# A change to a kernel

A Trainium2 kernel in raw Bass. Each change is traced through the code before it is run; then its result is given, and at the end why.

## The inputs

From the reference program:

~~~python
D_MODEL = 1024
BATCH = 1
SEQ = 512
DEPTH = 2
N_MEM = 256
A_HEADS = 8
A_HEAD_DIM = 64
A_WIDTH = A_HEADS * A_HEAD_DIM
KV_RANK = 128
IDX_HEADS = 8
IDX_DIM = 32
TOPK_MAX = 256
Q_BLOCK = 128
POOL_WINDOWS = (2, 4, 8, 16)
N_POOL_GROUPS = 4
POOL_GROUP = 64
POOL_WIDTH = N_POOL_GROUPS * POOL_GROUP
C_HEADS = 4
C_HEAD_DIM = 64
C_WIDTH = C_HEADS * C_HEAD_DIM
N_BRANCH = 3
REL_BUCKETS = 32
REL_MAX_DIST = 128
D_FF = 2816
EPS = 1e-6
NEG = -1e30
IN_SPLITS = (A_WIDTH, KV_RANK, IDX_HEADS * IDX_DIM, IDX_DIM, IDX_HEADS,
             POOL_WIDTH, C_WIDTH, N_BRANCH * D_MODEL)
IN_WIDTH = sum(IN_SPLITS)
kernel_name = "hybrid_dsa_pool_memattn_macaron"
_drawn_inputs = setup_inputs
def setup_inputs(seed: int = 0) -> dict:
    key = jax.random.key(seed)
    ks = jax.random.split(key, 24)
    f32 = jnp.float32
    L = DEPTH
    def nrm(k, shape, fan_in):
        return jax.random.normal(k, shape, f32) * fan_in ** -0.5
    def gain(k, shape):
        return 1.0 + 0.05 * jax.random.normal(k, shape, f32)
    return {
        "x": jax.random.normal(ks[0], (BATCH, SEQ, D_MODEL), f32),
        "mem": jax.random.normal(ks[1], (BATCH, N_MEM, D_MODEL), f32),
        "rel_bias": 0.5 * jax.random.normal(ks[2], (REL_BUCKETS, A_HEADS), f32),
        "ffn1_norm": gain(ks[3], (L, D_MODEL)),
        "ffn1_w_in": nrm(ks[4], (L, D_MODEL, 2 * D_FF), D_MODEL),
        "ffn1_w_out": nrm(ks[5], (L, D_FF, D_MODEL), D_FF),
        "mix_norm": gain(ks[6], (L, D_MODEL)),
        "w_in": nrm(ks[7], (L, D_MODEL, IN_WIDTH), D_MODEL),
        "kv_norm": gain(ks[8], (L, KV_RANK)),
        "w_uk": nrm(ks[9], (L, KV_RANK, A_HEADS, A_HEAD_DIM), KV_RANK),
        "w_uv": nrm(ks[10], (L, KV_RANK, A_HEADS, A_HEAD_DIM), KV_RANK),
        "w_pool": nrm(ks[11], (L, N_POOL_GROUPS, POOL_GROUP, POOL_GROUP), POOL_GROUP),
        "pool_scale": gain(ks[12], (L, POOL_WIDTH)),
        "mem_norm": gain(ks[13], (L, D_MODEL)),
        "w_mem_kv": nrm(ks[14], (L, D_MODEL, 2 * C_WIDTH), D_MODEL),
        "w_branch_a": nrm(ks[15], (L, A_WIDTH, D_MODEL), A_WIDTH),
        "w_branch_b": nrm(ks[16], (L, POOL_WIDTH, D_MODEL), POOL_WIDTH),
        "w_branch_c": nrm(ks[17], (L, C_WIDTH, D_MODEL), C_WIDTH),
        "w_out": nrm(ks[18], (L, D_MODEL, D_MODEL), D_MODEL),
        "ffn2_norm": gain(ks[19], (L, D_MODEL)),
        "ffn2_w_in": nrm(ks[20], (L, D_MODEL, 2 * D_FF), D_MODEL),
        "ffn2_w_out": nrm(ks[21], (L, D_FF, D_MODEL), D_FF),
        "final_norm": gain(ks[22], (D_MODEL,)),
    }
def setup_inputs(seed=0):
    import zlib
    import numpy as np
    out = dict(_drawn_inputs(seed))
    spreads = {}
    factors = {'kv_norm': 4.947, 'mem_norm': 8.0}
    for name, (base, spread) in spreads.items():
        noise = np.random.default_rng([zlib.crc32(name.encode()), seed]).standard_normal(out[name].shape)
        drawn = base * np.exp(spread * noise) if base else spread * noise
        out[name] = __import__('jax').numpy.asarray(drawn.astype(out[name].dtype))
    for name, factor in factors.items():
        out[name] = (out[name] * factor).astype(out[name].dtype)
    return out
~~~

## The kernel

This version passes the check below. Parts that the changes do not touch are left out, as marked.

~~~python
import math
from collections import namedtuple
from contextlib import ExitStack
import numpy as np
import concourse.bass as bass
from concourse import mybir
F32 = mybir.dt.float32
F32R = mybir.dt.float32r
ALU = mybir.AluOpType
ACT = mybir.ActivationFunctionType
AX = mybir.AxisListType
P = 128
D = 1024
T = 512
L = 2
M = 256
KD = D // P
QB = T // P
H = 8
# ... lines 20 to 35 left out
RAW_SLOTS, SPLIT_SLOTS, BANKS = 2, 4, 4
TH = T // 2
# ... lines 38 to 41 left out
def lay_pairs():
# ... lines 43 to 47 left out
    for pos, (kind, group, at) in enumerate(order):
# ... lines 49 to 52 left out
        unit += 2 * int(kind == "S")
    return flow, count["S"], count["7"], hid, unit
FLOW, N_S, N_K, N_HID, OUT_UNIT = lay_pairs()
OUT_CHUNK = OUT_UNIT
U_FFN = C_FFN = OUT_UNIT + KD
N_GROUP = {"A": 0, "B": 1}
assert N_K % 2 == 0 and U_FFN % 4 == 0
def pair_of(kind, group, at):
# ... lines 61 to 70 stand in the diff
SUMS_AT = {-1: (0,), 1: (1,), 2: (2, 3)}
SUMS_AT_LAUNCH = {1: (0, 1), 2: (2, 3)}
U_MEM, C_MEM = U_FFN, C_FFN
U_IN, C_IN = U_MEM + 4, C_MEM + 4
# ... lines 75 to 77 left out
U_WO, C_WO = U_BA + KD, C_BA + KD
# ... lines 79 to 108 left out
PAIRED = (2, 3)
STEPS = attention_steps()
SOFTMAX = [i for i, s in enumerate(STEPS) if s[0] in "AC"]
# ... lines 112 to 120 left out
    kind, i = slot
# ... lines 122 to 134 left out
    plan, at, scored = {}, 0, 0
    for s in slots:
        kind, i = s
# ... lines 138 to 164 left out
        for _, kind, n, _ in PLAN[slot]:
# ... lines 166 to 175 left out
S_INDEX = {u: n for n, u in enumerate(S_USES)}
# ... lines 177 to 207 left out
def trunk(nc, xT, memT, wA, wO, wC, wM, wR, par, const, hot, out, bias_once, bias_rows):
    ctx = ExitStack()
    with ctx:
        def sb(name, shape, dt=F32, scope=ctx):
            return scope.enter_context(nc.sbuf_tensor(name, shape, dt))
        def sem(name):
            return ctx.enter_context(nc.semaphore(name))
# ... lines 215 to 224 left out
        with ExitStack() as unrounded:
            wS = sb("wS", [P, SPLIT_SLOTS * 8 * P], F32, unrounded)
# ... lines 227 to 232 left out
        rms = sb("rms", [P, T])
        ssq = sb("ssq", [P, T])
        ta = sb("ta", [P, T])
# ... lines 236 to 238 left out
        sg = sb("sg", [P, 2, T])
# ... lines 240 to 244 left out
        with ExitStack() as ffn:
# ... lines 246 to 251 left out
            with ExitStack() as unrounded:
                sumS = sb("sumS", [P, KD, T], F32, unrounded)
            sumL = sb("sumL", [P, KD, T], F32R, ffn)
            with ExitStack() as within:
                keep = sb("keep", [P, 2, T], F32, within)
            ssqH, ssqL = sb("ssqH", [P, T], F32R, ffn), sb("ssqL", [P, T], F32R, ffn)
            mem_rms = sb("mem_rms", [P, M], F32, ffn)
        mem_piece = keep[:, :, :].rearrange("p a (b m) -> p (a b) m", m=M)
# ... lines 260 to 330 left out
        wH_flat, wL_flat = (t[:, :, :].rearrange("p s n -> p (s n)") for t in (wH, wL))
        def half_slot(t, n):
            return t[:, n * 4 * P:(n + 1) * 4 * P]
        def quarter(name):
            at = ("A11", "A12", "A21", "A22").index(name)
            return raw[:, at // 2, (at % 2) * 4 * P:(at % 2) * 4 * P + 4 * P]
        def weights_at(name, g):
            if name == "S3":
                return 4 if g % 2 == 0 else 7
            return {"A11": 0, "A12": 1, "S2": 2, "S1": 3, "A22": 5, "S4": 6}[name]
# ... lines 341 to 346 left out
        def ffn_at(l, f):
            return l * 2 + f
        def sums_at(l, f):
            return SUMS_AT if l or f else SUMS_AT_LAUNCH
        def k_at(l, f, p):
            return ffn_at(l, f) * N_K + p.n
        def s_at(l, f, p):
            return ffn_at(l, f) * N_S + p.n
        def hid_at(l, f, p):
            return ffn_at(l, f) * N_HID + p.hid
        def last_k(l, f):
            return ffn_at(l, f) * N_K + N_K - 1
        def hidden_row(p):
            if p.group == "C":
                hi, lo, n = (earlyH, earlyL, p.at) if p.at < 2 else (far4H, far4L, p.at - 2)
                return hi[:, n, :], lo[:, n, :]
# ... lines 363 to 372 stand in the diff
        def gain(at, k):
            return pr[:, bass.ds(at + k, 1)]
        bank = [ctx.enter_context(nc.psum_tensor(f"bank{i}", [P, 512], F32)) for i in range(BANKS - 2)]
        banks_two = ctx.enter_context(nc.psum_tensor("banks_two", [P, 2, 512], F32))
        bank += [banks_two[:, i, :] for i in range(2)]
        sbank = [ctx.enter_context(nc.psum_tensor(f"sbank{i}", [P, 512], F32)) for i in range(2)]
        tbank = ctx.enter_context(nc.psum_tensor("tbank", [P, 512], F32))
        obank = ctx.enter_context(nc.psum_tensor("obank", [P, 512], F32))
# ... lines 381 to 395 left out
        evacuated = sem("evacuated")
        quarter_landed = {n: sem("quarter_" + n) for n in ("A11", "A21", "A22", "A12")}
        pool_sum = sem("pool_sum")
        a22_copied = sem("a22_copied")
        vector_sum = sem("vector_sum")
        k_rounded = sem("k_rounded")
        late_rounded = sem("late_rounded")
        pool_low = sem("pool_low")
        vector_low = sem("vector_low")
        late_low = sem("late_low")
        product_done = sem("product_done")
        first_copied = sem("first_copied")
        mixed = sem("mixed")
        mixed_two = sem("mixed_two")
        crossed = sem("crossed")
        k_scaled = sem("k_scaled")
        k_sigmoid = sem("k_sigmoid")
# ... lines 413 to 418 stand in the diff
        mem_piece_landed = sem("mem_piece_landed")
        sum_row = sem("sum_row")
        token_sum = sem("token_sum")
# ... lines 422 to 425 left out
        gated = sem("gated")
        hidden_high = sem("hidden_high")
# ... lines 428 to 443 left out
        mem_squared = sem("mem_squared")
        mem_ssq = sem("mem_ssq")
        mem_normed = sem("mem_normed")
# ... lines 447 to 497 left out
        def slot_used(eng, l, f, p, name):
# ... lines 499 to 503 left out
            else:
                before = g - 2 if name == "S3" else g - 1
# ... lines 506 to 511 left out
        class Steps:
            def __init__(self, eng, s):
                self.eng, self.s, self.n = eng, s, 0
            def done(self, ins):
                self.n += 1
                ins.then_inc(self.s, 1)
# ... lines 518 to 526 left out
        def _(sp):
# ... lines 528 to 548 left out
            def layer(l):
# ... lines 550 to 557 left out
                def quarters_free(q, g):
                    if q == "A11":
                        sp.wait_ge(pool_low, pool_lows_to(g, "A11"))
                    elif q == "A12":
                        sp.wait_ge(pool_low, pool_lows_to(g, "A12"))
                        sp.wait_ge(vector_sum, 2 * g + 2)
                    elif q == "A21":
                        sp.wait_ge(pool_sum, 2 * g + 2)
                    else:
                        sp.wait_ge(pool_sum, 2 * g + 2)
                        sp.wait_ge(a22_copied, g + 1)
                def load_seven(f, p, src):
                    g = k_at(l, f, p)
                    for q in ("A11", "A12", "A21", "A22"):
                        s, half = int(q[1]) - 1, int(q[2]) - 1
                        if p.run == 0:
                            sp.wait_ge(split_done, l * UNITS + u_first[f] + p.unit - 2 + s + 1 + RAW_SLOTS)
                        else:
                            quarters_free(q, g - 1)
                        sp.dma_start(quarter(q), src(s)[:, half * 4 * P:half * 4 * P + 4 * P]
                                     ).then_inc(quarter_landed[q], 16)
                def load_mem_piece(group):
                    last = pair_of("K", group, 7)
# ... lines 581 to 586 stand in the diff
                    for p in FLOW:
                        if p.kind == "S":
                            for s in range(2):
                                if p.unit + s < RAW_SLOTS and f == 0:
                                    continue
                                sp.wait_ge(split_done, l * UNITS + unit + p.unit + s + 1)
                                sp.dma_start(raw[:, s, :], wA[l * 88 + 44 * f + 2 * p.at + s, :, :]
                                             ).then_inc(raw_landed[s], 16)
                        elif p.kind == "K":
                            if f == 0 and (p.group, p.at) == ("C", 4):
                                sp.wait_ge(product_done, 7 * k_at(l, f, pair_of("O", "B", 3)) + 7)
                                sp.dma_start(mem[:, :, :], memT).then_inc(mem_loaded, 16)
                            n = l * 88 + 44 * f + 2 * (GROUPS[p.group][0] + p.at)
                            load_seven(f, p, lambda s: wA[n + s, :, :])
                        else:
                            if f == 0 and (p.group, p.at) == ("A", 0):
                                sp.wait_ge(token_ready, 4 * ffn_at(l, f) + 4)
                                sp.dma_start(pr[:, :], par[l, :, :]).then_inc(par_loaded, 16)
# ... lines 605 to 613 left out
                with sp.Fori(0, 2) as j:
                    for i in range(12):
# ... lines 616 to 618 left out
                        if kind < 2:
                            src = wM[bass.ds(l * 48 + j * 8 + (24 + 2 * f + kind), 1), :, :]
                        else:
                            src = wR[bass.ds(l * 16 + j * 4 + f, 1), :, :]
# ... lines 623 to 637 left out
        def _(pool):
# ... lines 639 to 669 left out
            for l in range(L):
# ... lines 671 to 675 left out
                def k_weights(f, p):
                    g = k_at(l, f, p)
                    def low(name):
# ... lines 679 to 683 left out
                        pool.tensor_tensor(half_slot(wL_flat, n), full, half_slot(wH_flat, n).bitcast(F32),
                                           ALU.subtract).then_inc(pool_low, 1)
# ... lines 686 to 688 left out
                    pool.tensor_tensor(half_slot(wS, weights_at("S3", g)), quarter("A11"), quarter("A21"),
                                       ALU.subtract).then_inc(pool_sum, 1)
                    low("A11")
                    low("A12")
                    pool.wait_ge(quarter_landed["A22"], 16 * (g + 1))
                    slot_used(pool, l, f, p, "S1")
                    pool.tensor_tensor(half_slot(wS, weights_at("S1", g)), quarter("A21"), quarter("A22"),
                                       ALU.add).then_inc(pool_sum, 1)
                    low("S3")
                    low("S1")
                def couple_lows(f, p):
                    c, j = couple_at(ffn_at(l, f), p), p.at % 4
                    for i, r in enumerate((2 * j + 1, 2 * j)):
                        pool.wait_ge(couple_sum, 3 * c + 3)
# ... lines 703 to 708 stand in the diff
                            split_piece(l, nth, s, half)
                    for p in FLOW:
                        if p.kind == "S":
                            for u in (p.unit, p.unit + 1):
                                if f == 0 and u < FIRST_PIECES:
                                    continue
                                split(l, (u_first[f] + u) // RAW_SLOTS, l * UNITS + u_first[f] + u, u % SPLIT_SLOTS,
# ... lines 716 to 724 stand in the diff
                        split(l, (first + s) // RAW_SLOTS, l * UNITS + first + s, s, N_OUT * P)
                    units(first, KD, N_OUT * P, skip=1)
                ffn_units(0)
# ... lines 728 to 736 left out
            for k in LAST_BY_POOL:
                pool.tensor_tensor(gate_a[:, k, :], h[:, k, :], rms[:, :], ALU.mult).then_inc(out_ready_pool, 1)
        @block.tensor
        def _(pe):
# ... lines 741 to 809 left out
            for l in range(L):
                def ffn(f, u_from, ssq_count, norm_n):
# ... lines 812 to 821 left out
                    def standard(p):
# ... lines 823 to 829 left out
                        for i in range(2):
# ... lines 831 to 845 left out
                            exact(dst[:, :], u % SPLIT_SLOTS, [(k, k) for k in range(KD)], u0H, u0L,
                                  before=weights).then_inc(unit_used, 1)
# ... lines 848 to 850 left out
                    def product(dst, g, name, token, begin=False, end=False):
                        n = weights_at(name, g)
                        for k in range(4):
                            cols = slice((4 * n + k) * P, (4 * n + k) * P + P)
                            a, b = wH_flat[:, cols], wL_flat[:, cols]
                            hi, lo = token(k)
# ... lines 857 to 876 left out
                    def seven_products(p):
# ... lines 878 to 881 left out
                        if p.kind == "O" and p.at == 0:
                            pe.wait_ge(pair_done, k_at(l, f, pair_of("K", p.group, 7)) + 1)
# ... lines 884 to 887 left out
                        if p.run == 0:
                            pe.wait_ge(token_ready, 4 * ffn_at(l, f) + 4)
                        pe.wait_ge(vector_low, g + 1)
                        product(bank[1][:, high], g, "S2", lambda k: sum_of(p, k, 2), end=True)
                        bank_free(p, 3)
                        pe.wait_ge(pool_low, pool_lows_to(g, "S1"))
# ... lines 894 to 899 stand in the diff
                        product(bank[2][:, high], g, "S4", lambda k: row(p, 4 + k, 1), end=True)
                    def outs():
                        u, c = l * UNITS + unit + OUT_UNIT, l * CHUNKS + chunk + OUT_CHUNK
                        def rows(i, ks):
                            for k in ks:
                                p = pair_of("K", "C", k)
                                if i < 2:
                                    pe.wait_ge(pair_done, k_at(l, f, p) + 1)
                                w = i % SPLIT_SLOTS
                                a, b = wH[:, w, k * P:(k + 1) * P], wL[:, w, k * P:(k + 1) * P]
                                hi, lo = hidden_row(p)
# ... lines 911 to 1169 left out
                for f in range(KD):
# ... lines 1171 to 1176 left out
                    exact(bank[(C_WO + f) % BANKS][:, :], (U_WO + f) % SPLIT_SLOTS, [(k, k) for k in range(KD)],
                          u1H, u1L, before=ready).then_inc(unit_used, 1)
# ... lines 1179 to 1185 left out
        def _(act):
# ... lines 1187 to 1220 left out
            act.activation(bias_table, tbank[0:H, 0:NBIAS], ACT.Copy).then_inc(bias_copied, 1)
            act.wait_ge(bias_copied, 1)
            act.dma_start(bias_once, bias_table).then_inc(bias_stored, 16)
            for l in range(L):
                def ffn(f, root_n):
# ... lines 1226 to 1228 left out
                    def sums_of_tokens(j):
# ... lines 1230 to 1235 left out
                        act.activation(tbank[:, :], h[:, j, :], ACT.Copy, scale=at[0][:, at[1] + j:at[1] + j + 1]
                                       ).then_inc(sum_row, 1)
                        for i in range(2):
                            act.wait_ge(token_sum, 2 * n + (i + 1))
                            act.activation(u1H[:, 2 * j + i, :], sbank[i][:, :], ACT.Copy).then_inc(token_high, 1)
# ... lines 1241 to 1249 stand in the diff
                        act.wait_ge(pool_sum, 2 * g + (1 if name == "S3" else 2))
                        act.activation(half_slot(wH_flat, n), half_slot(wS, n), ACT.Copy).then_inc(k_rounded, 1)
                    def round_quarter(p, name):
                        g = k_at(l, f, p)
                        act.wait_ge(quarter_landed[name], 16 * (g + 1))
                        slot_used(act, l, f, p, name)
                        act.activation(half_slot(wH_flat, weights_at(name, g)), quarter(name), ACT.Copy
                                       ).then_inc(k_rounded, 1)
                    def round_s2(p):
                        g = k_at(l, f, p)
                        act.wait_ge(vector_sum, 2 * g + 2)
                        slot_used(act, l, f, p, "S2")
                        act.activation(half_slot(wH_flat, weights_at("S2", g)), sbank[0][:, :], ACT.Copy
                                       ).then_inc(k_rounded, 1)
                    def round_late(p, name):
                        g = k_at(l, f, p)
# ... lines 1266 to 1273 stand in the diff
                            act.activation(sg[:, 0, :], ta[:, :], ACT.Sigmoid).then_inc(k_sigmoid, 1)
                        else:
                            act.wait_ge(scaled, s_at(l, f, p) + 1)
# ... lines 1277 to 1292 stand in the diff
                            act.wait_ge(couple_sum, 3 * c + 2 + i)
                            act.activation(sumH[:, r, :], sumS[:, r, :], ACT.Copy).then_inc(couple_high, 1)
                    def square_mem(p):
                        act.wait_ge(mem_piece_landed, l * 32 + 16 * N_GROUP[p.group] + 16)
                        act.activation(mem_piece[:, p.at, :], mem_piece[:, p.at, :], ACT.Square).then_inc(mem_squared, 1)
                    def window(last, now, then):
                        seven_then = then is not None and then.kind != "S"
                        seven_now = now is not None and now.kind != "S"
                        if seven_now:
                            round_late(now, "A22")
                        if seven_then:
                            round_quarter(then, "A11")
                        if last is not None and last.kind == "K":
                            sigmoid(last)
                        if seven_now:
# ... lines 1308 to 1327 stand in the diff
                        pairs = [None] + FLOW + [None]
                        for last, now, then in zip(pairs, pairs[1:-1], pairs[2:]):
                            window(last, now, then)
                            for j in sums_at(l, f).get(now.pos, ()):
# ... lines 1332 to 1369 left out
                def exps(i):
# ... lines 1371 to 1374 left out
                    src = sbank[n % 2]
# ... lines 1376 to 1514 left out
                for k in range(KD):
                    src = bank[(C_WO + k) % BANKS][:, :]
# ... lines 1517 to 1545 left out
        def _(dve):
# ... lines 1547 to 1591 left out
            for l in range(L):
                def ffn(f, norm_n):
# ... lines 1594 to 1596 left out
                    def sums_of_tokens(j):
                        n = 4 * ffn_at(l, f) + j
                        at = (cst, K_GAIN) if f == 0 and l == 0 else (pr, G_NEXT if f == 0 else G_FFN2)
                        near, far = (at[0][:, at[1] + k:at[1] + k + 1] for k in (j, 4 + j))
# ... lines 1601 to 1609 left out
                        dve.scalar_tensor_tensor(sbank[0][:, TH:T], h[:, 4 + j, 0:TH], far, sbank[1][:, 0:TH],
                                                 ALU.mult, ALU.subtract).then_inc(token_sum, 1)
                        dve.scalar_tensor_tensor(sbank[1][:, TH:T], h[:, 4 + j, TH:T], far, tbank[:, TH:T],
                                                 ALU.mult, ALU.subtract).then_inc(token_sum, 1)
                        for i in range(2):
                            dve.wait_ge(token_high, 2 * n + (i + 1))
                            dve.wait_ge(token_sum, 2 * n + (i + 1))
                            ins = dve.tensor_tensor(u1L[:, 2 * j + i, :], sbank[i][:, :],
                                                    u1H[:, 2 * j + i, :].bitcast(F32), ALU.subtract)
                        ins.then_inc(token_ready, 1)
                    def sum_two(p):
                        g = k_at(l, f, p)
# ... lines 1622 to 1628 stand in the diff
                        dve.wait_ge(quarter_landed["A12"], 16 * (g + 1))
                        dve.wait_ge(late_low, 2 * g)
                        dve.wait_ge(vector_sum, 2 * g + 1)
                        dve.tensor_tensor(sbank[1][:, :], quarter("A12"), sbank[0][:, :], ALU.subtract
                                          ).then_inc(vector_sum, 1)
                    def low_s2(p):
                        g = k_at(l, f, p)
                        n = weights_at("S2", g)
                        dve.wait_ge(k_rounded, rounds_to(g, "S2"))
                        dve.tensor_tensor(half_slot(wL_flat, n), sbank[0][:, :], half_slot(wH_flat, n).bitcast(F32),
                                          ALU.subtract).then_inc(vector_low, 1)
                    def low_late(p, name):
# ... lines 1641 to 1647 stand in the diff
                        dve.wait_ge(unit_used, unit_at(l, unit + p.unit))
                        dve.tensor_tensor(a, a, rms[:, :], ALU.mult).then_inc(scaled, 1)
                    def twice(t):
                        return t.unsqueeze(1).broadcast_to([P, 2, TH])
                    def halves(t):
                        return t.rearrange("p (a t) -> p a t", a=2)
# ... lines 1654 to 1667 stand in the diff
                    def finish_blocks(p):
# ... lines 1669 to 1681 stand in the diff
                        g = k_at(l, f, p)
# ... lines 1683 to 1699 stand in the diff
                            dve.wait_ge(k_scaled, n + 1)
                            own.done(dve.tensor_tensor(bank[2][:, :], bank[2][:, :], ta[:, :], ALU.mult))
                            own.wait()
                            if p.group == "C":
# ... lines 1704 to 1710 stand in the diff
                        dve.wait_ge(sigmoid_ready, n + 1)
# ... lines 1712 to 1721 stand in the diff
                        else:
# ... lines 1723 to 1750 stand in the diff
                        if last is not None:
                            if last.kind != "S":
                                finish_blocks(last)
                            if last.kind == "O":
                                add_rows(last)
                            else:
                                gate(last)
                        if seven_now:
# ... lines 1759 to 1782 stand in the diff
                        pairs = [None] + FLOW + [None]
                        for last, now, then in zip(pairs, pairs[1:-1], pairs[2:]):
                            window(last, now, then)
                            for j in sums_at(l, f).get(now.pos, ()):
# ... lines 1787 to 1797 left out
                def finish_h(k, ps, sq, scale, n, g, hi, lo):
                    row = (lambda t: t[:, k, :]) if isinstance(k, int) else (
                        lambda t: t[:, bass.ds(k, 1), :].rearrange("p a t -> p (a t)"))
                    dve.scalar_tensor_tensor(ps, ps, scale, row(h), ALU.mult, ALU.add).then_inc(h_added, 1)
# ... lines 1802 to 1826 left out
                def norm_mem():
# ... lines 1828 to 1830 left out
                    for k in range(KD):
                        ins = dve.tensor_tensor(mem[:, k, :], mem[:, k, :], mem_rms[:, :], ALU.mult)
# ... lines 1833 to 1878 left out
                def add_score(s):
# ... lines 1880 to 1883 left out
                    src = sbank[S_INDEX[("score", s, 0)] % 2]
# ... lines 1885 to 1920 left out
                def logits(i):
# ... lines 1922 to 1925 left out
                    src = sbank[n % 2]
# ... lines 1927 to 1936 left out
                    elif kind == "A":
# ... lines 1938 to 1943 left out
                        width, near = P * (a + 1), P * max(a - 1, 0)
# ... lines 1945 to 1986 left out
                def low_turned(i):
# ... lines 1988 to 1993 left out
                    if lows_to(i) == 1:
                        last = SOFTMAX.index(STEPS.index(("A", PAIRED[0] - 1, H - 1)))
# ... lines 1996 to 2012 left out
                for at in SLOTS:
# ... lines 2014 to 2019 left out
                    if kind == "in":
                        off = i if i < N_IN else N_IN + 3 * ((i - N_IN) // 2) + (i - N_IN) % 2
                        cof = i if i < N_IN else N_IN + 4 * ((i - N_IN) // 2) + (i - N_IN) % 2
                        src = bank[(C_IN + cof) % BANKS][:, :]
# ... lines 2024 to 2035 left out
                    else:
# ... lines 2037 to 2041 left out
                        last = bank[(c + 1) % BANKS][:, :]
# ... lines 2043 to 2131 left out
        at = {"q": 0, "ckv": 512, "iq": 640, "misc": 896, "z": 936, "qc": 1192, "gate": 1448}
# ... lines 2133 to 2143 left out
        after = a["ffn1_norm"][l + 1] if l + 1 < L else a["final_norm"]
# ... lines 2145 to 2168 left out
~~~

## The check

Each version is built for the chip and then run in the instruction-level simulator with its race detector on. The run must end, and the outputs must be finite and agree with the reference within bounds. A version can fail by a data race, a semaphore race, a deadlock, NaN or inf, wrong values, a read of memory that it has not written, or a refusal by the build. The simulator fills memory that was never written with NaN and refuses most reads of bytes that still belong to an earlier tile. The race detector takes semaphore waits and drains, with what follows from them, as order. Queue order serves between TensorE's matmuls and transposes, except in the row-tile case below; on another engine it does not order a compute instruction's write after an earlier compute instruction's read, whatever the distance. It also counts as data races, when nothing orders them, two engines on one PSUM bank and 32-partition quadrant, reads included; two matmuls from different row tiles of one tiling mode into one bank and quadrant; and two Pool instructions in which different Q7 cores both read or both write the same 16 partitions, the cores being counted from each operand's start partition. A wait on an engine's compute instruction covers its earlier compute instructions. Most reads of SBUF or PSUM bytes last written under another tensor's name are refused, padding included.

## Change 1, to the kernel above

~~~diff
--- before.py
+++ after.py
@@ -61,10 +61,8 @@
     return next(p for p in FLOW if p.group == group and p.at == at and (p.kind == "O") == (kind == "O"))
 def in_couple(p):
     return p.kind != "O" and p.group in "AB"
-def couples_due(now, last):
-    if now is not None and now.pos in (4, 5):
-        return [FLOW[2 * (now.pos - 4) + 1]]
-    return [last] if last is not None and last.kind == "K" and last.group in "AB" and last.at >= 4 else []
+def second_of(p):
+    return in_couple(p) and p.at >= 4
 def couple_at(ffn, p):
     return ffn * 8 + N_GROUP[p.group] * 4 + p.at % 4
 PRODUCTS = ("A11", "A12", "S2", "S1", "S3", "A22", "S4")
@@ -363,10 +361,10 @@
             if p.at < 4:
                 return near4H[:, p.at, :], near4L[:, p.at, :]
             return far4H[:, p.at - 4, :], far4L[:, p.at - 4, :]
-        def kept(p):
-            return keep[:, p.at % 2, :] if p.at >= 4 else sumS[:, 2 * p.at, :]
-        def a22_bank(g):
-            return (tbank, obank)[g % 2]
+        def made_in(p):
+            return obank if p.kind == "S" else bank[2]
+        def summed(f_at, p):
+            return 3 * couple_at(f_at, p) + (3 if p.at >= 4 else 1)
         u_first, c_first = (0, U_FFN2), (0, C_FFN2)
         def masks(qb):
             return causal if qb == 0 else picks[qb][:, :]
@@ -413,6 +411,8 @@
         k_gated = sem("k_gated")
         k_high = sem("k_high")
         pair_done = sem("pair_done")
+        cross_copied = sem("cross_copied")
+        first_kept = sem("first_kept")
         couple_sum = sem("couple_sum")
         couple_high = sem("couple_high")
         couple_low = sem("couple_low")
@@ -581,6 +581,8 @@
                     sp.wait_ge(pair_done, k_at(l, 0, last) + 1)
                     sp.wait_ge(couple_sum, 3 * couple_at(ffn_at(l, 0), last) + 3)
                     n = 4 * N_GROUP[group]
+                    if n:
+                        sp.wait_ge(mem_ssq, l * KD + n)
                     sp.dma_start(mem_piece[:, :, :], memT[:, n:n + 4, :]).then_inc(mem_piece_landed, 16)
                 def ffn_units(f):
                     unit = u_first[f]
@@ -703,6 +705,18 @@
                         pool.wait_ge(couple_high, 2 * c + i + 1)
                         pool.tensor_tensor(sumL[:, r, :], sumS[:, r, :], sumH[:, r, :].bitcast(F32), ALU.subtract
                                            ).then_inc(couple_low, 1)
+                def add_mem(p):
+                    k = 4 * N_GROUP[p.group] + p.at
+                    pool.wait_ge(mem_squared, l * KD + k + 1)
+                    if k == 0:
+                        if l:
+                            pool.wait_ge(mem_normed, l)
+                        pool.tensor_scalar(mem_rms[:, :], mem_piece[:, p.at, :], 1.0, 0.0, ALU.mult, ALU.add
+                                           ).then_inc(mem_ssq, 1)
+                        return
+                    pool.wait_ge(mem_ssq, l * KD + k)
+                    pool.tensor_tensor(mem_rms[:, :], mem_piece[:, p.at, :], mem_rms[:, :], ALU.add
+                                       ).then_inc(mem_ssq, 1)
                 def ffn_units(f):
                     if f == 0:
                         for nth, (s, half) in enumerate(PIECE_ORDER):
@@ -716,9 +730,11 @@
                                       1024)
                         else:
                             k_weights(f, p)
-                        if p.pos > 0:
-                            for q in couples_due(FLOW[p.pos - 1], FLOW[p.pos - 2] if p.pos > 1 else None):
-                                couple_lows(f, q)
+                        before = FLOW[p.pos - 2] if p.pos >= 2 else None
+                        if before is not None and second_of(before):
+                            couple_lows(f, before)
+                        if before is not None and before.kind == "O" and f == 0:
+                            add_mem(before)
                     first = u_first[f] + OUT_UNIT
                     for s in range(SPLIT_SLOTS):
                         pool.wait_ge(product_done, slots_left(last_k(l, f), s))
@@ -894,6 +910,9 @@
                         product(bank[3][:, low], g, "S1", lambda k: sum_of(p, k, 1), begin=True)
                         product(bank[3][:, high], g, "S3", lambda k: sum_of(p, k, 3), end=True)
                         bank_free(p, 2)
+                        before = FLOW[p.pos - 1]
+                        if before.kind == "K" and in_couple(before):
+                            pe.wait_ge(couple_sum, summed(ffn_at(l, f), before))
                         pe.wait_ge(late_low, 2 * g + 1)
                         product(bank[2][:, low], g, "A22", lambda k: sum_of(p, k, 4), begin=True)
                         pe.wait_ge(late_low, 2 * g + 2)
@@ -1241,9 +1260,9 @@
                     def copy_a22(p):
                         g = k_at(l, f, p)
                         act.wait_ge(quarter_landed["A22"], 16 * (g + 1))
-                        if g >= 2:
-                            act.wait_ge(late_low, 2 * (g - 2) + 1)
-                        act.activation(a22_bank(g)[:, :], quarter("A22"), ACT.Copy).then_inc(a22_copied, 1)
+                        if g:
+                            act.wait_ge(late_low, 2 * (g - 1) + 1)
+                        act.activation(tbank[:, :], quarter("A22"), ACT.Copy).then_inc(a22_copied, 1)
                     def round_sum(p, name):
                         g = k_at(l, f, p)
                         n = weights_at(name, g)
@@ -1266,8 +1285,7 @@
                         act.wait_ge(vector_sum, 2 * g + 2)
                         slot_used(act, l, f, p, name)
                         act.activation(half_slot(wH_flat, weights_at(name, g)),
-                                       (a22_bank(g) if name == "A22" else sbank[1])[:, :], ACT.Copy
-                                       ).then_inc(late_rounded, 1)
+                                       (tbank if name == "A22" else sbank[1])[:, :], ACT.Copy).then_inc(late_rounded, 1)
                     def sigmoid(p):
                         if p.kind == "K":
                             act.wait_ge(k_scaled, hid_at(l, f, p) + 1)
@@ -1277,16 +1295,22 @@
                             act.activation(sg[:, 0, :], banks_of(p)[0][:, :], ACT.Sigmoid).then_inc(sigmoid_ready, 1)
                     def copy_first(p):
                         act.wait_ge(product_done, 7 * k_at(l, f, p) + 1)
-                        act.activation(sg[:, 0, 0:TH], bank[0][:, 0:TH], ACT.Copy).then_inc(first_copied, 1)
+                        act.activation(ta[:, 0:TH], bank[0][:, 0:TH], ACT.Copy).then_inc(first_copied, 1)
+                    def copy_cross(p):
+                        act.wait_ge(mixed, k_at(l, f, p) + 1)
+                        act.activation(ta[:, TH:T], obank[:, TH:T], ACT.Copy).then_inc(cross_copied, 1)
                     def high(p):
                         hi = hidden_row(p)[0]
-                        src = bank[2] if p.group == "C" else kept(p)
                         if p.kind == "K":
                             act.wait_ge(k_gated, hid_at(l, f, p) + 1)
-                            act.activation(hi, src[:, 0:hi.shape[-1]], ACT.Copy).then_inc(k_high, 1)
                         else:
                             act.wait_ge(gated, s_at(l, f, p) + 1)
-                            act.activation(hi, src[:, 0:hi.shape[-1]], ACT.Copy).then_inc(hidden_high, 1)
+                        src = made_in(p)[:, :]
+                        if in_couple(p) and p.at < 4:
+                            act.activation(sumS[:, 2 * p.at, :], src, ACT.Copy).then_inc(first_kept, 1)
+                            act.wait_ge(first_kept, couple_at(ffn_at(l, f), p) + 1)
+                            src = sumS[:, 2 * p.at, 0:TH]
+                        act.activation(hi, src, ACT.Copy).then_inc(k_high if p.kind == "K" else hidden_high, 1)
                     def couple_highs(p):
                         c, j = couple_at(ffn_at(l, f), p), p.at % 4
                         for i, r in enumerate((2 * j + 1, 2 * j)):
@@ -1308,20 +1332,23 @@
                             round_late(now, "S4")
                         if seven_then:
                             round_quarter(then, "A12")
-                            copy_a22(then)
                         if last is not None and last.kind != "O":
                             high(last)
                         if seven_now:
                             copy_first(now)
                         if seven_then:
+                            copy_a22(then)
                             round_sum(then, "S3")
                         if now is not None and now.kind == "S":
                             sigmoid(now)
                         if seven_then:
                             round_s2(then)
+                        if seven_now:
+                            copy_cross(now)
+                        if seven_then:
                             round_sum(then, "S1")
-                        for p in couples_due(now, last):
-                            couple_highs(p)
+                        if last is not None and second_of(last):
+                            couple_highs(last)
                         if last is not None and last.kind == "O" and f == 0:
                             square_mem(last)
                     def hidden():
@@ -1622,7 +1649,7 @@
                         dve.wait_ge(pool_sum, 2 * g + 1)
                         dve.wait_ge(a22_copied, g + 1)
                         dve.wait_ge(vector_low, g)
-                        dve.tensor_tensor(sbank[0][:, :], a22_bank(g)[:, :], half_slot(wS, weights_at("S3", g)),
+                        dve.tensor_tensor(sbank[0][:, :], tbank[:, :], half_slot(wS, weights_at("S3", g)),
                                           ALU.subtract).then_inc(vector_sum, 1)
                     def sum_four(p):
                         g = k_at(l, f, p)
@@ -1641,7 +1668,7 @@
                         g = k_at(l, f, p)
                         n = weights_at(name, g)
                         dve.wait_ge(late_rounded, 2 * g + (1 if name == "A22" else 2))
-                        dve.tensor_tensor(half_slot(wL_flat, n), (a22_bank(g) if name == "A22" else sbank[1])[:, :],
+                        dve.tensor_tensor(half_slot(wL_flat, n), (tbank if name == "A22" else sbank[1])[:, :],
                                           half_slot(wH_flat, n).bitcast(F32), ALU.subtract).then_inc(late_low, 1)
                     def scale_first(p):
                         a = banks_of(p)[0][:, :]
@@ -1654,14 +1681,16 @@
                     def mix_first(p):
                         g = k_at(l, f, p)
                         own.wait()
+                        if p.run == 0:
+                            dve.wait_ge(couple_sum, summed(ffn_at(l, f), FLOW[p.pos - 1]))
                         dve.wait_ge(product_done, 7 * g + 3)
                         dve.wait_ge(first_copied, g + 1)
-                        dve.tensor_tensor(halves(ta[:, :]), halves(bank[1][:, :]), twice(sg[:, 0, 0:TH]), ALU.add
+                        dve.tensor_tensor(halves(obank[:, :]), halves(bank[1][:, :]), twice(ta[:, 0:TH]), ALU.add
                                           ).then_inc(mixed, 1)
                     def mix_two(p):
                         g = k_at(l, f, p)
                         dve.wait_ge(product_done, 7 * g + 5)
-                        dve.wait_ge(mixed, g + 1)
+                        dve.wait_ge(cross_copied, g + 1)
                         dve.wait_ge(crossed, g)
                         dve.tensor_tensor(halves(sg[:, 1, :]), halves(bank[3][:, :]), twice(ta[:, TH:T]), ALU.add
                                           ).then_inc(mixed_two, 1)
@@ -1669,13 +1698,12 @@
                         g = k_at(l, f, p)
                         dve.wait_ge(product_done, 7 * g + 7)
                         dve.wait_ge(mixed_two, g + 1)
-                        own.done(dve.tensor_tensor(ta[:, TH:T], bank[2][:, TH:T], sg[:, 1, 0:TH], ALU.add))
+                        own.done(dve.tensor_tensor(obank[:, TH:T], bank[2][:, TH:T], sg[:, 1, 0:TH], ALU.add))
                         own.wait()
-                        scaled_rows = dve.tensor_tensor(ta[:, :], ta[:, :], rms[:, :], ALU.mult)
                         if p.kind == "K":
-                            scaled_rows.then_inc(k_scaled, 1)
+                            dve.tensor_tensor(ta[:, :], obank[:, :], rms[:, :], ALU.mult).then_inc(k_scaled, 1)
                         else:
-                            own.done(scaled_rows)
+                            own.done(dve.tensor_tensor(obank[:, :], obank[:, :], rms[:, :], ALU.mult))
                         dve.tensor_tensor(halves(bank[2][:, :]), banks_two[:, :, 0:TH], twice(sg[:, 1, TH:T]), ALU.add
                                           ).then_inc(crossed, 1)
                     def add_rows(p):
@@ -1683,17 +1711,12 @@
                         dve.wait_ge(crossed, g + 1)
                         own.done(dve.tensor_tensor(bank[2][:, :], bank[2][:, :], rms[:, :], ALU.mult))
                         own.wait()
-                        for i, made in ((0, ta), (1, bank[2])):
+                        for i, made in ((0, obank), (1, bank[2])):
                             row = h[:, 2 * p.at + i, :]
                             own.done(dve.scalar_tensor_tensor(row, made[:, :], 0.5, row, ALU.mult, ALU.add))
                         own.wait()
                         dve.sem_inc(pair_done, 1)
                     def gate(p):
-                        dst = bank[2][:, :] if p.group == "C" else kept(p)
-                        if p.group != "C" and p.at >= 4:
-                            dve.wait_ge(couple_sum, 3 * max(couple_at(ffn_at(l, f), p) - 1, 0))
-                        if f == 0 and (p.group, p.at) == ("B", 4):
-                            dve.wait_ge(mem_ssq, l * KD + 4)
                         if p.kind == "K":
                             g, n = k_at(l, f, p), hid_at(l, f, p)
                             dve.wait_ge(crossed, g + 1)
@@ -1704,7 +1727,7 @@
                                 own.done(dve.tensor_tensor(bank[2][:, :], bank[2][:, :], rms[:, :], ALU.mult))
                                 own.wait()
                             dve.wait_ge(k_sigmoid, n + 1)
-                            dve.tensor_tensor(dst, bank[2][:, :], sg[:, 0, :], ALU.mult).then_inc(k_gated, 1)
+                            dve.tensor_tensor(bank[2][:, :], bank[2][:, :], sg[:, 0, :], ALU.mult).then_inc(k_gated, 1)
                             return
                         n = s_at(l, f, p)
                         a, b = banks_of(p)
@@ -1712,10 +1735,12 @@
                         own.done(dve.tensor_tensor(ta[:, :], a[:, :], sg[:, 0, :], ALU.mult))
                         own.wait()
                         dve.wait_ge(unit_used, unit_at(l, unit + p.unit + 1))
-                        dve.tensor_tensor(dst, b[:, :], ta[:, :], ALU.mult).then_inc(gated, 1)
+                        if p.pos:
+                            dve.wait_ge(couple_sum, summed(ffn_at(l, f), FLOW[p.pos - 1]))
+                        dve.tensor_tensor(obank[:, :], b[:, :], ta[:, :], ALU.mult).then_inc(gated, 1)
                     def low(p):
                         hi, lo = hidden_row(p)
-                        src = (bank[2] if p.group == "C" else kept(p))[:, 0:hi.shape[-1]]
+                        src = made_in(p)[:, 0:hi.shape[-1]]
                         if p.kind == "K":
                             dve.wait_ge(k_high, hid_at(l, f, p) + 1)
                             dve.tensor_tensor(lo, src, hi.bitcast(F32), ALU.subtract).then_inc(pair_done, 1)
@@ -1723,28 +1748,20 @@
                             dve.wait_ge(hidden_high, s_at(l, f, p) + 1)
                             dve.tensor_tensor(lo, src, hi.bitcast(F32), ALU.subtract).then_inc(evacuated, 2)
                     def couple_sums(p):
-                        n, j = 3 * couple_at(ffn_at(l, f), p), p.at % 4
+                        c, j = couple_at(ffn_at(l, f), p), p.at % 4
                         left, right = slice(0, TH), slice(TH, T)
-                        near, cross, own_two = sumS[:, 2 * j, :], sumS[:, 2 * j + 1, :], kept(p)
+                        near, cross, made = sumS[:, 2 * j, :], sumS[:, 2 * j + 1, :], made_in(p)
                         if p.at < 4:
-                            dve.tensor_tensor(near[:, left], near[:, right], near[:, left], ALU.subtract
+                            dve.wait_ge(first_kept, c + 1)
+                            dve.tensor_tensor(near[:, left], made[:, right], near[:, left], ALU.subtract
                                               ).then_inc(couple_sum, 1)
                             return
-                        dve.wait_ge(couple_sum, n + 1)
-                        dve.tensor_tensor(halves(cross), twice(own_two[:, right]), halves(near), ALU.subtract
+                        dve.wait_ge(couple_sum, 3 * c + 1)
+                        dve.tensor_tensor(halves(cross), twice(made[:, right]), halves(near), ALU.subtract
                                           ).then_inc(couple_sum, 1)
-                        dve.wait_ge(couple_sum, n + 2)
-                        dve.tensor_tensor(near[:, right], own_two[:, left], cross[:, left], ALU.subtract
+                        dve.wait_ge(couple_sum, 3 * c + 2)
+                        dve.tensor_tensor(near[:, right], made[:, left], cross[:, left], ALU.subtract
                                           ).then_inc(couple_sum, 1)
-                    def add_mem(p):
-                        k = 4 * N_GROUP[p.group] + p.at
-                        dve.wait_ge(mem_squared, l * KD + k + 1)
-                        if k == 0:
-                            dve.tensor_copy(mem_rms[:, :], mem_piece[:, p.at, :]).then_inc(mem_ssq, 1)
-                            return
-                        dve.wait_ge(mem_ssq, l * KD + k)
-                        dve.tensor_tensor(mem_rms[:, :], mem_piece[:, p.at, :], mem_rms[:, :], ALU.add
-                                          ).then_inc(mem_ssq, 1)
                     def window(last, now, then):
                         seven_then = then is not None and then.kind != "S"
                         seven_now = now is not None and now.kind != "S"
@@ -1759,24 +1776,21 @@
                             low_late(now, "A22")
                         if last is not None and last.kind != "O":
                             low(last)
+                        if last is not None and last.kind == "K" and in_couple(last):
+                            couple_sums(last)
                         if seven_now:
                             low_late(now, "S4")
                         elif now is not None:
                             scale_first(now)
+                        if last is not None and last.kind == "S":
+                            couple_sums(last)
                         if seven_then:
                             sum_two(then)
                             sum_four(then)
                         if seven_now:
                             mix_first(now)
-                        if now is not None and now.pos in (3, 4):
-                            for p in FLOW[2 * (now.pos - 3):2 * (now.pos - 3) + 2]:
-                                couple_sums(p)
-                        if last is not None and last.kind == "K" and in_couple(last):
-                            couple_sums(last)
                         if seven_then:
                             low_s2(then)
-                        if last is not None and last.kind == "O" and f == 0:
-                            add_mem(last)
                         if seven_now:
                             mix_two(now)
                     def hidden():
~~~

### Trace

1. Hunks in order.
- `couples_due` is replaced by `second_of` (A/B pairs with `at >= 4`).
- `kept` and `a22_bank` go. `made_in` gives `obank` for S pairs and `bank[2]` otherwise. `summed` gives a `couple_sum` count.
- New semaphores `cross_copied`, `first_kept`.
- SP `load_mem_piece`: waits on `mem_ssq` for group B.
- Pool: gains `add_mem` (`mem_rms`, `mem_piece`, `mem_squared`, `mem_ssq`, `mem_normed`). `couple_lows` and `add_mem` are keyed to `FLOW[p.pos - 2]`.
- PE: waits on `couple_sum` before writing `bank[2]`.
- ACT: `copy_a22` and, for "A22", `round_late` always use `tbank`. `copy_first` writes `ta[:, 0:TH]`. New `copy_cross` copies `obank` to `ta[:, TH:T]`. `high` reads `made_in` and, for couple pairs with `at < 4`, copies it into `sumS`. The window is reordered.
- DVE: `sum_two` and `low_late` read `tbank`. `mix_first`, `finish_blocks` and `add_rows` use `obank`. `mix_two` waits on `cross_copied`. `gate` writes `bank[2]` or `obank`. `couple_sums` reads `made_in`. `add_mem` is removed and the window is reordered.

2. Shapes in ACT `high`. The old source was `src[:, 0:hi.shape[-1]]`. The new one is the full 512 columns, except for couple pairs with `at < 4`, where it is `sumS[:, 2 * p.at, 0:TH]`. So `near4H` rows are presumably TH wide. `far4H` serves group C (`at - 2`) and A/B with `at >= 4`; its allocation is left out, so the width cannot be read. Writing `sumS` as F32 from PSUM is legal for ScalarE.

3. `tbank` as the single A22 bank. The writer is `copy_a22(then)` with index g+1. The readers of g's data:
- ACT `round_late(now, "A22")`.
- DVE `sum_two`.
- DVE `low_late`.

`copy_a22` waits `late_low >= 2*(g-1)+1` in its own index, which is `low_late(A22)` of the previous pair. That instruction waited on `late_rounded` and follows `sum_two` on DVE, so all three readers are covered. For g=1 the wait is 1 and for g=5 it is 9. ACT `round_late` against DVE `sum_two` on the bank is closed by `vector_sum >= 2g+2`. Ordering against `sums_of_tokens` writes of `tbank` depends on lines 1230–1235 and 1601–1609, which are left out.

4. `ta[:, 0:TH]` written by `copy_first(now)`. Earlier readers are ACT `sigmoid(last)` and DVE `gate(last)`. For a K `last`, `high(last)` precedes it and waits on `k_gated`. That gate waited on `k_sigmoid` and follows the `ta` multiply, so both are covered. For an S `last`, `high` waits on `gated`, the instruction that reads `ta`. For an O `last`, the readers are `mix_first(last)` and `mix_two(last)`. ACT already waited `mixed >= g` in `copy_cross(last)`, which closes the left half.

5. `ta[:, TH:T]` written by `copy_cross(now)`. It waits `mixed >= g+1`, which covers all earlier DVE work, `mix_two(last)` included. ACT's own sigmoid read is covered through `k_gated`. The later full write in `finish_blocks` follows `mixed_two`, which follows `cross_copied`. The chain holds.

6. `obank` for seven-product pairs. `mix_first(g)` writes it; one PSUM input and a PSUM fp32 output are legal. ACT reads it after `mixed`. DVE next touches it in `finish_blocks`, after `mixed_two` and hence after `cross_copied`. The next `mix_first` writes over the read `ta = obank * rms` with `k_scaled`; `gate` waits `k_scaled >= n+1` on DVE in between. After an O pair, `add_rows` ends in `own.wait()`. For the first seven pair after an S pair, `p.run == 0` waits on `summed(FLOW[p.pos-1])`. That covers `couple_sums` and, earlier on DVE, `low`, which waited on `hidden_high`. Every instruction here has at most one PSUM tensor input, since `h`, `sg`, `rms` and `sumS` are SBUF.

7. `obank` for S pairs. `gate(p)` waits on `summed(prev)`, which covers the previous pair's DVE reads. ACT's reads finish before `hidden_high`, since the last ACT instruction covers the earlier copy. `low` waits on that count before DVE reads the bank. For `p.pos == 0` the ordering after attention's use of `obank` lies in lines left out.

8. `couple_sum` counts. The question is whether 1+2 increments per couple arrive in the order c=0,1,…. The waits assume `3c+1` after the first member and `3c+3` after the second, so FLOW must alternate at=j and at=j+4. The old code supports this: `FLOW[0:2]` and `FLOW[2:4]` were couples, and `FLOW[1]` and `FLOW[3]` were the due ones. For c=0 the counts are 1, then 2, 3. For c=7 they are 22, 23, 24. The next ffn starts at 8·3. `first_kept` rises once per couple, so `c+1` matches. `summed` on an O predecessor would give a wrong count. It is used only with `run == 0` or with S pairs at `pos > 0`, whose predecessors are couple pairs if the S pairs lead the flow. `run` is defined in lines left out.

9. `bank[2]` reuse by PE. `low(last)` increments `pair_done`, but `couple_sums(last)` now reads the bank afterwards. The new PE wait on `summed(before)` closes that. On deadlock: DVE runs `couple_sums(last)` before `low_late(now, "S4")`, and it needs only `first_kept` from `high(last)`. That needs `k_gated`, which comes earlier on DVE. No cycle forms.

10. ACT's write of `sumS[:, 2*at, :]` against Pool `couple_lows` and ACT `couple_highs` of the same rows one group earlier. Between groups A and B the O pairs of A consume `sumL` on PE. Their `product_done` is waited on by `copy_first`, which carries the Pool reads transitively, given a PE wait on `couple_low` in the lines left out. `sumS` is allocated in a closed scope and may alias `sumL`. The old DVE write had no extra wait either, and its path ran through the same `product_done`.

11. Timing of `couple_lows`. With the S couples at positions 0–3:
- `couple_lows(FLOW[1])` runs on Pool after position 3's split.
- ACT `couple_highs(FLOW[1])` runs in the window with now at position 2.
- The DVE sums run in that same window.

All of these come earlier than before and depend only on earlier work. For K pairs the trigger equals the old `last` rule.

12. Pool `add_mem`. Both operands are SBUF starting at partition 0, so each Q7 core keeps its own 16 partitions. Consecutive adds wait on `mem_ssq`: 1…7 for l=0 and 9…15 for l=1. For k=0, l=1 the wait is `mem_normed >= 1`. `mem_piece` aliases `keep`, which `gate` no longer writes. The removed wait at ("B", 4) used to order `gate`'s write of `keep` after the reads. The new SP wait `mem_ssq >= l*8+4` orders the group B load after Pool's reads. `add_mem(before)` fires at `pos+2`, and C pairs follow O-B (the K C4 load waits on O-B3), so every O pair gets its add. Pool waits on `square_mem(last)`, at the end of ACT's window `pos+1`. That window needs `pool_sum` of pair `pos+2`, which `k_weights` issues before `add_mem`.

13. `copy_a22(then)` moves after `copy_first(now)`. `copy_first` needs product 1 of now, whose weights were rounded a window earlier. DVE `sum_two(then)` waits on `a22_copied` after `low_late(now)`, whose `late_rounded` increments come earlier on ACT. There is no cycle. `copy_cross` needs `mix_first`, which precedes `low_s2` on DVE and needs `product_done >= 7g+3` only.

14. Weighing. No printed line shows a certain fault. The riskiest new access is PE overwriting `bank[2]` while `couple_sums` reads it, closed by `pe.wait_ge(couple_sum, summed(...))`. Residual risk sits with `tbank` against `sums_of_tokens` and with `obank` at the ffn boundary, both decided in unprinted lines. The forecast is a pass.

Verdict before the run: it passes the check (chance of passing: 62 in 100).

### Result

The version passed the check.

## Why change 1 passed

A near version failed with a data race:

~~~text
PsumBankConflict: PSUM bank conflict (core 0): DVE READ(obank) and the earlier Activation READ(obank) both use PSUM bank 7, partitions 0-31, and nothing orders them: the earlier instruction is Activation instruction #32 and engine DVE is only synchronized with Activation instructions through #31.
Prior Instruction I-20928 : ACT Activation out=[dt.float32@sumS_set:[[4096, 128], [1, 512]]] in=[dt.float32@obank_set:[[512, 128], [1, 512]], 0, 1, 0] func=ActivationFunctionType.Copy  update:S[first_kept]++1
[cut]
~~~

From that version to this one:

~~~diff
--- before.py
+++ after.py
@@ -1300,15 +1300,16 @@
                         act.wait_ge(mixed, k_at(l, f, p) + 1)
                         act.activation(ta[:, TH:T], obank[:, TH:T], ACT.Copy).then_inc(cross_copied, 1)
-                    def keep_first(p):
-                        act.activation(sumS[:, 2 * p.at, :], made_in(p)[:, :], ACT.Copy).then_inc(first_kept, 1)
                     def high(p):
                         hi = hidden_row(p)[0]
-                        src = made_in(p)
                         if p.kind == "K":
                             act.wait_ge(k_gated, hid_at(l, f, p) + 1)
-                            act.activation(hi, src[:, 0:hi.shape[-1]], ACT.Copy).then_inc(k_high, 1)
                         else:
                             act.wait_ge(gated, s_at(l, f, p) + 1)
-                            act.activation(hi, src[:, 0:hi.shape[-1]], ACT.Copy).then_inc(hidden_high, 1)
+                        src = made_in(p)[:, :]
+                        if in_couple(p) and p.at < 4:
+                            act.activation(sumS[:, 2 * p.at, :], src, ACT.Copy).then_inc(first_kept, 1)
+                            act.wait_ge(first_kept, couple_at(ffn_at(l, f), p) + 1)
+                            src = sumS[:, 2 * p.at, 0:TH]
+                        act.activation(hi, src, ACT.Copy).then_inc(k_high if p.kind == "K" else hidden_high, 1)
                     def couple_highs(p):
                         c, j = couple_at(ffn_at(l, f), p), p.at % 4
@@ -1334,6 +1335,4 @@
                         if last is not None and last.kind != "O":
                             high(last)
-                            if in_couple(last) and last.at < 4:
-                                keep_first(last)
                         if seven_now:
                             copy_first(now)
~~~

The tightest place is `obank` for an S pair with `at < 4`, which ScalarE and VectorE both read. The message counts two engines on one PSUM bank and quadrant as a conflict, reads included. The Trainium skill's "PSUM — Partial Sum Buffer" agrees: it lists a ScalarE read against a VectorE read as a collision.

DVE `low` reads `made_in(p)` after `dve.wait_ge(hidden_high, s_at(l, f, p) + 1)` and has no wait on `first_kept`. In the near version `high` raised `hidden_high`, and `keep_first` then read `obank` again. That second read is I-20928: in `obank_set`, out `sumS_set`, 512 columns, raising `first_kept`. It is Activation #32, while DVE was synchronized through #31, likely the `hidden_high` copy. The DVE reader is cut from the message. It is likely `low`, since `couple_sums` waits on `first_kept`.

In the passing version the copy into `sumS[:, 2 * p.at, :]` comes first. `act.wait_ge(first_kept, couple_at(ffn_at(l, f), p) + 1)` follows, and `hi` is then rounded from `sumS[:, 2 * p.at, 0:TH]`. So `hidden_high` rises only after ScalarE's read of the bank has finished, and that wait also orders the read of `sumS` after its write. `k_high` protects `bank[2]` the same way for K pairs; a failure there is not run. The pass settles nothing about the chip.

The trace in hindsight. The forecast was right. Step 7 decided it: "ACT's reads finish before `hidden_high`". Step 14 ranked `bank[2]` riskiest, while the near version failed on `obank`.

Step 13 is false in "needs `product_done >= 7g+3` only": `mix_first` also waits on `own.wait()`, `first_copied >= g + 1` and, at `p.run == 0`, `couple_sum`. Step 9's "needs only `first_kept`" holds for `at < 4`; for `at >= 4` the waits are `couple_sum >= 3c+1` and `3c+2`. Step 8 is false in "It is used only with `run == 0` or with S pairs at `pos > 0`": PE also waits on `summed` before it writes `bank[2]`, guarded by `before.kind == "K" and in_couple(before)`, so its count is right there too.

Steps 2, 3, 7, 8, 10 and 12 rested partly on left-out lines; step 10 guessed an alias. The pass settles, for the simulator, the widths in `high`, `tbank` against `sums_of_tokens`, and `obank` at the ffn boundary.

To carry over. When a change adds a second ScalarE read of a PSUM bank that VectorE reads next, check that the semaphore VectorE waits on is raised by ScalarE's last read of that bank, by a later ScalarE compute instruction or drain, or by an engine that has waited for one of these, since two reads by different engines also conflict.
